# A change to a kernel

A Trainium2 kernel in raw Bass. Each change is traced through the code before it is run; then its result is given, and at the end why.

## The inputs

From the reference program:

~~~python
D_MODEL = 1024
BATCH = 1
SEQ = 1024
DEPTH = 1
CHUNK = 64
CONV_DIM = 512
CONV_WIDTH = 31
SB_HEADS = 8
SB_HEAD_DIM = 64
SB_DIM = SB_HEADS * SB_HEAD_DIM
Q_BLOCK = 128
N_BRANCH = 2
PEER_HEADS = 8
PEER_KEY_DIM = 256
PEER_HALF = PEER_KEY_DIM // 2
N_KEYS = 128
N_EXPERTS = N_KEYS * N_KEYS
PEER_TOPK = 16
TOKEN_BLOCK = 128
LN_EPS = 1e-5
DEEPNORM_ALPHA = (2.0 * DEPTH) ** 0.25
DEEPNORM_BETA = (8.0 * DEPTH) ** -0.25
COL_CONV = 0
COL_Q = COL_CONV + 2 * CONV_DIM
COL_K = COL_Q + SB_DIM
COL_V = COL_K + SB_DIM
COL_GATE = COL_V + SB_DIM
IN_COLS = COL_GATE + N_BRANCH * D_MODEL
kernel_name = "hybrid_conv_stickbreak_peer_deepnorm"
_drawn_inputs = setup_inputs
def setup_inputs(seed: int = 0) -> dict:
    key = jax.random.key(seed)
    ks = jax.random.split(key, 24)
    L, D = DEPTH, D_MODEL
    f32 = jnp.float32
    nrm = lambda k, shape, s: jax.random.normal(k, shape, f32) * s
    x = jax.random.normal(ks[0], (BATCH, SEQ, D), f32)
    w_in = nrm(ks[1], (L, D, IN_COLS), D ** -0.5)
    col_scale = jnp.ones((IN_COLS,), f32).at[COL_V:COL_GATE].set(DEEPNORM_BETA)
    w_in = w_in * col_scale
    b_in = nrm(ks[2], (L, IN_COLS), 0.02)
    conv_w_dw = nrm(ks[3], (L, CONV_WIDTH, CONV_DIM), CONV_WIDTH ** -0.5)
    conv_b_dw = nrm(ks[4], (L, CONV_DIM), 0.02)
    conv_ln_g = 1.0 + nrm(ks[5], (L, CONV_DIM), 0.02)
    conv_ln_b = nrm(ks[6], (L, CONV_DIM), 0.02)
    conv_w_pw2 = nrm(ks[7], (L, CONV_DIM, D), DEEPNORM_BETA * CONV_DIM ** -0.5)
    conv_b_pw2 = nrm(ks[8], (L, D), 0.02)
    sb_w_o = nrm(ks[9], (L, SB_DIM, D), DEEPNORM_BETA * SB_DIM ** -0.5)
    w_out = nrm(ks[10], (L, D, D), DEEPNORM_BETA * D ** -0.5)
    b_out = nrm(ks[11], (L, D), 0.02)
    ln1_g = 1.0 + nrm(ks[12], (L, D), 0.02)
    ln1_b = nrm(ks[13], (L, D), 0.02)
    peer_w_q = nrm(ks[14], (L, D, PEER_HEADS * PEER_KEY_DIM), D ** -0.5)
    peer_keys_1 = nrm(ks[15], (L, PEER_HEADS, N_KEYS, PEER_HALF), PEER_HALF ** -0.5)
    peer_keys_2 = nrm(ks[16], (L, PEER_HEADS, N_KEYS, PEER_HALF), PEER_HALF ** -0.5)
    peer_u = nrm(ks[17], (L, N_EXPERTS, D), D ** -0.5)
    peer_v = nrm(ks[18], (L, N_EXPERTS, D), DEEPNORM_BETA)
    ln2_g = 1.0 + nrm(ks[19], (L, D), 0.02)
    ln2_b = nrm(ks[20], (L, D), 0.02)
    return {"x": x, "w_in": w_in, "b_in": b_in,
            "conv_w_dw": conv_w_dw, "conv_b_dw": conv_b_dw,
            "conv_ln_g": conv_ln_g, "conv_ln_b": conv_ln_b,
            "conv_w_pw2": conv_w_pw2, "conv_b_pw2": conv_b_pw2,
            "sb_w_o": sb_w_o, "w_out": w_out, "b_out": b_out,
            "ln1_g": ln1_g, "ln1_b": ln1_b,
            "peer_w_q": peer_w_q, "peer_keys_1": peer_keys_1, "peer_keys_2": peer_keys_2,
            "peer_u": peer_u, "peer_v": peer_v,
            "ln2_g": ln2_g, "ln2_b": ln2_b}
def setup_inputs(seed=0):
    import zlib
    import numpy as np
    out = dict(_drawn_inputs(seed))
    spreads = {}
    factors = {'b_in': 3.204,
     'conv_b_dw': 3.484,
     'conv_ln_g': 4.199,
     'conv_ln_b': 4.323,
     'conv_b_pw2': 2.834,
     'ln2_g': 2.836,
     'ln2_b': 2.949}
    for name, (base, spread) in spreads.items():
        noise = np.random.default_rng([zlib.crc32(name.encode()), seed]).standard_normal(out[name].shape)
        drawn = base * np.exp(spread * noise) if base else spread * noise
        out[name] = __import__('jax').numpy.asarray(drawn.astype(out[name].dtype))
    for name, factor in factors.items():
        out[name] = (out[name] * factor).astype(out[name].dtype)
    return out
~~~

## The kernel

This version passes the check below. Parts that the changes do not touch are left out, as marked.

~~~python
import math
from contextlib import ExitStack
import concourse.bass as bass
from concourse import mybir
F32 = mybir.dt.float32
F32R = mybir.dt.float32r
BF16 = mybir.dt.bfloat16
U32 = mybir.dt.uint32
ALU = mybir.AluOpType
ACT = mybir.ActivationFunctionType
AX_X = mybir.AxisListType.X
P = 128
D = 1024
S = 1024
KD = D // P
NB = S // P
HALF = 512
# ... lines 18 to 20 left out
PAD = TAPS - 1
HEADS = 8
DH = 64
PAIRS = HEADS // 2
PH = 8
NKEY = 128
TOPK = 16
# ... lines 28 to 32 left out
BLK = 4
QUAD = 32
# ... lines 35 to 43 left out
    def __init__(self, eng, sem, base=0, started=None):
        self.eng, self.sem, self.base, self.n, self.started = eng, sem, base, 0, started
# ... lines 46 to 52 left out
class Again:
    def __init__(self, sem, spent):
        self.sem, self.spent = sem, spent
def wait_again(eng, again, value):
    eng.wait_ge(again.sem, again.spent + value)
# ... lines 58 to 64 left out
DENSE = 2
GB = NB - DENSE
TURNS = GB * PH
STEPS = TOPK // 2
ALONE = 3
# ... lines 70 to 95 left out
SLABS = ([(0, h) for h in range(PH)] + [(0, h) for h in range(ALONE)] + [(1, h) for h in range(PH)]
         + [(1, h) for h in range(ALONE_LATE)])
LATE_SLAB = PH + ALONE
# ... lines 99 to 108 left out
def slab_alone(i):
    return i < ALONE or LATE_SLAB <= i < LATE_SLAB + ALONE_LATE
def slab_blocks(i):
    if slab_alone(i):
        return 0, 1
    return (1, BLK) if PH <= i < LATE_SLAB or i >= LATE_SLAB + PH else (0, BLK)
def slab_in_turn(t):
# ... lines 116 to 135 stand in the diff
          b_out_d, ln1_g_d, ln1_b_d, ln2_g_d, ln2_b_d, g_d, act_d, out_d):
    ctx = ExitStack()
    with ctx:
# ... lines 139 to 141 left out
        def overlay(name, first, last, dt):
            with ExitStack() as below:
                if first:
                    below.enter_context(nc.sbuf_tensor(name + "_below", [P, first * KB], F32))
                return below.enter_context(nc.sbuf_tensor(name, [P, (last - first) * KB], dt))
        arena_low = overlay("arena_low", 0, LOW, F32)
        arena_high = overlay("arena_high", LOW, HIGH, F32)
        x_hi_bytes = overlay("x_hi_bytes", 64, 80, F32R)
        wv_hi_bytes = overlay("wv_hi_bytes", 80, 96, F32R)
# ... lines 151 to 153 left out
        w1_hi_bytes = overlay("w1_hi_bytes", 96, 112, F32R)
# ... lines 155 to 160 stand in the diff
            arena, first = (arena_low, 0) if kib < LOW else (arena_high, LOW)
            flat = arena[:, int((kib - first) * KB):int((kib - first) * KB) + n]
            if len(shape) == 1:
                return flat
            if len(shape) == 2:
                return flat.rearrange("p (a b) -> p a b", b=shape[1])
            return flat.rearrange("p (a b c) -> p a b c", b=shape[1], c=shape[2])
# ... lines 168 to 193 left out
        def split_products(out, w_pair, x_pair, first, last):
            (w_hi, w_lo), (x_hi, x_lo) = w_pair, x_pair
            nc.tensor.matmul(out, w_hi, x_hi, start=first, stop=False)
            nc.tensor.matmul(out, w_hi, x_lo, start=False, stop=False)
            return nc.tensor.matmul(out, w_lo, x_hi, start=False, stop=last)
# ... lines 199 to 215 left out
        ln1_g_bc = [at(56, D), at(168, D)]
# ... lines 217 to 222 stand in the diff
        conv_in_late = [at(192, HALF + 2 * (PAD // 2 + 1)), at(77, HALF + 2 * (PAD // 2 + 1))]
# ... lines 224 to 237 left out
        store = at(160, BLK - 1, PH, 2 * NKEY)
# ... lines 239 to 249 left out
        soft = at(203.25, TOPK)
# ... lines 251 to 264 stand in the diff
        d_onehot = at(25, TOPK, 2 * TOPK)
        d_cand = at(27, TOPK, TOPK)
        picks = at(28, DENSE, 3, P)
        picksT = at(25, DENSE, 3, P)
# ... lines 269 to 297 left out
        iota128 = small("iota128", [P])
# ... lines 299 to 301 left out
        ps = ctx.enter_context(nc.psum_tensor("ps", [P, 8, HALF], F32))
        ps_flat = ps[:, :, :].rearrange("p a b -> p (a b)")
        xT_in = [sem(f"xT_in{k}") for k in range(KD)]
# ... lines 305 to 328 left out
        beta_done = sem("beta_done")
        stick_zero = sem("stick_zero")
        starts_ready = sem("starts_ready")
        stick_done = sem("stick_done")
        att_done = sem("att_done")
# ... lines 334 to 337 left out
        wgate_in = [sem(f"wgate_in{j}") for j in range(2)]
        wbranch_in = [sem(f"wbranch_in{j}") for j in range(4)]
# ... lines 340 to 355 left out
        wout_done = sem("wout_done")
# ... lines 357 to 365 left out
        slab_in = sem("slab_in")
# ... lines 367 to 369 left out
        q_psum = sem("q_psum")
        q_ready = sem("q_ready")
        score_psum = sem("score_psum")
        score_ready = sem("score_ready")
# ... lines 374 to 406 left out
        wconv_in = [sem(f"wconv_in{j}") for j in range(2)]
# ... lines 408 to 422 left out
        branch_late = sem("branch_late")
# ... lines 424 to 430 stand in the diff
        d_step = Again(beta_done, 32)
# ... lines 432 to 434 left out
        picks_turned = Again(v_done, 4)
        picks_ready = Again(v_read, 4)
        hot_ready = Again(att_kq_done, 32)
# ... lines 438 to 448 stand in the diff
        block = ctx.enter_context(nc.Block())
        TOPK_STEPS = 19
        FIRST_STEPS = 22
        def query_bank(i):
# ... lines 453 to 458 stand in the diff
        def rows_at(G):
# ... lines 460 to 466 left out
        def _(sp_eng):
            sp_eng.dma_start(w_ring[:, 0, :, :].rearrange("p a b -> p (a b)"), w_proj_d[0, :, :]).then_inc(w_in[0], 16)
            for k in range(KD):
                sp_eng.dma_start(xT[:, k, :], xT_d[:, k, 0, :]).then_inc(xT_in[k], 16)
# ... lines 471 to 515 left out
            def load_slab(i):
                c, h = SLABS[i]
# ... lines 518 to 523 stand in the diff
            def store_out(pb):
                sp_eng.wait_ge(out_ready, pb + 1)
                sp_eng.dma_start(out_d[row_of(pb):row_of(pb) + P, :], pre2).then_inc(stored, 16)
            def load_w_late(m):
                if m >= 2:
                    sp_eng.wait_ge(branch_late, m - 1)
                sp_eng.dma_start(w_mix_late[m % 2], w_mix_d[m, :, :]).then_inc(wgate_in[m % 2], 16)
            def load_part(i):
# ... lines 532 to 538 left out
                sp_eng.dma_start(w_part[i % 4], src).then_inc(w_in[i % 4], 16)
# ... lines 540 to 598 left out
            load_wout_late(3)
# ... lines 600 to 618 stand in the diff
            def store_g(i):
# ... lines 620 to 661 stand in the diff
                sp_eng.wait_ge(out_ready, GB + 1 + j)
                sp_eng.dma_start(out_d[row_of(GB + j):row_of(GB + j) + P, :], dense_y[j]).then_inc(stored, 16)
            sp_eng.wait_ge(stored, 16 * NB)
        @block.gpsimd
        def _(pool):
# ... lines 667 to 706 left out
        def _(pe):
# ... lines 708 to 849 left out
            def transposes(pb):
# ... lines 851 to 857 left out
                for k in range(KD):
                    last = nc.tensor.transpose(ps_flat[:, bank * HALF + k * P:bank * HALF + (k + 1) * P],
                                               x1[c][:, j, k * P:(k + 1) * P], ident)
# ... lines 861 to 880 stand in the diff
                    pe.wait_ge(q_ready, half + 1)
                    return nc.tensor.matmul(ps[:, 4 + half, 0:NKEY], qT_block[:, half, :], keys[:, hs], start=True, stop=True)
                for half in range(2):
# ... lines 884 to 890 stand in the diff
                        first_scores(0).then_inc(turned_half, 1)
                first_scores(1).then_inc(score_psum, 1)
            def queries_chunk(i, half, k0, k1):
                c, _ = SLABS[i]
                j0, j1 = slab_blocks(i)
# ... lines 896 to 907 stand in the diff
            def scores(i):
                c, _ = SLABS[i]
                j0, j1 = slab_blocks(i)
                pe.wait_ge(q_ready, 2 * i + 2)
                if i >= 1:
                    pe.wait_ge(score_ready, i)
                if i == ALONE:
                    pe.wait_ge(glu_gate_ready, 1)
                elif ALONE < i < LATE_SLAB:
                    pe.wait_ge(glu_late_done, (i - ALONE) // 2 + 1)
                keys = slab[c][:, KD * 2 * P:KD * 2 * P + 2 * NKEY]
                for j in range(j0, j1):
                    for half in range(2):
                        if slab_alone(i):
# ... lines 922 to 928 stand in the diff
            def experts(t, g):
# ... lines 930 to 933 left out
                for turn in range(4):
                    s, h = 2 * g + turn // 2, turn % 2
                    cs = slice(D + h * HALF, D + (h + 1) * HALF)
# ... lines 937 to 1117 left out
            def spread(n):
                if n == 0:
                    pe.wait_ge(rows_in, 64)
                    pe.wait_ge(score_ready, PH)
# ... lines 1122 to 1128 left out
                for h in range(2):
# ... lines 1130 to 1186 stand in the diff
                    for n in range(v_first(v), v_first(v + 1)):
                        v_tile(n)
            def select(t, g):
# ... lines 1190 to 1192 left out
                if slab_alone(i):
# ... lines 1194 to 1199 stand in the diff
                pieces = (0, 3, 6, 9, 12, 16)
# ... lines 1201 to 1237 left out
        def _(act):
# ... lines 1239 to 1278 left out
            def round_w(m):
                act.wait_ge(wgate_in[m % 2], (m // 2 + 1) * 16)
                for g in range(2):
                    nc.scalar.activation(w_hi_r[:, m % 2, g * D:(g + 1) * D], w_gate[:, m % 2, g * D:(g + 1) * D],
                                         ACT.Copy).then_inc(w_rounded, 1)
# ... lines 1284 to 1367 left out
            def x1T_out(pb):
# ... lines 1369 to 1371 left out
                nc.scalar.activation(x1T[:, j, :, :].rearrange("p a b -> p (a b)"),
                                     ps_flat[:, bank * HALF:(bank + 2) * HALF], ACT.Copy).then_inc(x1T_ready, 1)
            def q_block_out(i):
                act.wait_ge(q_psum, 2 * i + 2)
                bank = query_bank(i)
                nc.scalar.activation(qT_block, ps[:, bank:bank + 2, 0:P], ACT.Copy).then_inc(q_ready, 2)
            def q_chunk_out(i, half):
# ... lines 1379 to 1385 stand in the diff
                j0, j1 = slab_blocks(i)
                act.wait_ge(score_psum, i + 1)
                if c == 1 and j1 > 1:
                    act.wait_ge(x1_ready, NB)
# ... lines 1390 to 1400 stand in the diff
                act.wait_ge(shifted, r + 1)
                nc.scalar.activation(soft, soft, ACT.Exp, accum_out=den[:, :]).then_inc(exp_ready, 1)
            def expert_weights(t, g, steps):
                act.wait_ge(dots_done, t * STEPS + g + 1)
                s0 = 2 * g
# ... lines 1406 to 1530 left out
            def dense_act(n):
                c, i = n // CH, n % CH
# ... lines 1533 to 1552 stand in the diff
                    wait_again(act, d_shifted, k + 1)
# ... lines 1554 to 1579 stand in the diff
                    return
                if slab_alone(i):
                    if g == (1 if t == 0 else 6):
                        q_block_out(i)
# ... lines 1584 to 1594 stand in the diff
                bank = row_bank(n)
                nc.scalar.activation(spread_rows[n], ps_flat[:, bank * HALF:(bank + 2) * HALF],
                                     ACT.Copy).then_inc(rows_spread, 1)
            def x1T_out_half(half):
                act.wait_ge(turned_half, half + 1)
                out = x1T[:, 0, CC * half:CC * half + CC, :].rearrange("p a b -> p (a b)")
                last = nc.scalar.activation(out, ps[:, 4 + half, :], ACT.Copy).then_inc(x1T_half, 1)
# ... lines 1602 to 1651 left out
        def _(dve):
# ... lines 1653 to 1951 left out
            def dense_pick(k, part, steps):
# ... lines 1953 to 1964 left out
                if part == 2:
# ... lines 1966 to 1974 left out
                    nc.vector.tensor_scalar(d_soft, d_top_s, d_top_s[:, 0:1], None, ALU.subtract).then_inc(d_shifted.sem, 1)
# ... lines 1976 to 1986 left out
                if part == 4:
                    wait_again(dve, d_exp, k + 1)
                    steps.link(nc.vector.reciprocal(d_rden, d_den))
                    nc.vector.tensor_scalar(picks[:, j, 2, h * TOPK:(h + 1) * TOPK], d_soft, d_rden, None,
# ... lines 1991 to 2003 stand in the diff
            def dense(G):
                k, part = divmod(G - PICK0, PICK_PARTS)
# ... lines 2006 to 2030 stand in the diff
# ... lines 2031 to 2034 left out
                nc.vector.scalar_tensor_tensor(out=conv_in_late[c % 2][:, 0:HALF], in0=ps[:, 6, :], scalar=cols[:, C_A + c:C_A + c + 1],
                                               in1=conv_in_late[c % 2][:, 0:HALF], op0=ALU.add, op1=ALU.mult).then_inc(glu_late_done, 1)
# ... lines 2037 to 2182 left out
def kernel(x, w_in, b_in, conv_w_dw, conv_b_dw, conv_ln_g, conv_ln_b, conv_w_pw2, conv_b_pw2, sb_w_o,
# ... lines 2184 to 2187 left out
    def arr(a):
        return np.asarray(a)[0]
    x2, wi, bi = arr(x)[::-1], arr(w_in), arr(b_in)
    col_q, col_k, col_v, col_g = 1024, 1536, 2048, 2560
    def ktile(w):
        return w.reshape(w.shape[0] // P, P, w.shape[1]).transpose(1, 0, 2)
# ... lines 2194 to 2202 left out
    data = {
# ... lines 2204 to 2207 left out
        "w_mix": np.stack([np.concatenate([slab(wi, col_g + m * P), slab(wi, col_g + D + m * P),
                                           slab(arr(conv_w_pw2), m * P), slab(arr(sb_w_o), m * P)], axis=1)
# ... lines 2210 to 2216 stand in the diff
        "ut": arr(peer_u).reshape(NKEY, NKEY, KD, P).transpose(0, 3, 2, 1).reshape(NKEY, P, D),
# ... lines 2218 to 2234 left out
~~~

## The check

Each version is built for the chip and then run in the instruction-level simulator with its race detector on. The run must end, and the outputs must be finite and agree with the reference within bounds. A version can fail by a data race, a semaphore race, a deadlock, NaN or inf, wrong values, a read of memory that it has not written, or a refusal by the build. The simulator fills memory that was never written with NaN and refuses most reads of bytes that still belong to an earlier tile.

## Change 1, to the kernel above

~~~diff
--- before.py
+++ after.py
@@ -116,20 +116,36 @@
     if t <= LATE_SLAB - 3:
         return t + 2
     return t - 30 + LATE_SLAB if 30 <= t < 30 + PH + ALONE_LATE else None
-U0 = 39 * 8
-U_STEPS, V_STEPS = 41, 31
-PICK0 = 32 * 8
-PICK_PARTS = 5
+U0 = 32 * STEPS
+V_STEPS = 36
+U_STEPS = TURNS * STEPS - U0 - V_STEPS
+PICK0 = 32 * STEPS
+PICK_PARTS = 4
 NT = NKEY
 CH = 8
 GROUPS = DENSE * P // 4
-G_STEP0 = 24
+USLOTS = 6
+VSLOTS = 6
+AHEAD = 2
+HALF_CH = CH // 2
+NQ = NT // HALF_CH
+G_STEP0 = PICK0 + DENSE * PH * PICK_PARTS - U0
+G_STEPS = 24
+KEPT = 2
+def g_first(o):
+    return GROUPS * o // G_STEPS
+def g_full(i):
+    return G_STEP0 + next(o for o in range(1, G_STEPS + 1) if g_first(o) >= GROUPS // 16 * (i + 1))
+def v_chunk(c):
+    return (c - KEPT) % (NT // CH)
+def v_expert(n):
+    return v_chunk(n // CH) * CH + n % CH
 def u_first(s):
     return NT * s // U_STEPS
 def v_first(v):
     return NT * v // V_STEPS
-def w_step(c):
-    return U_STEPS + max(v for v in range(V_STEPS) if v_first(v) <= c * CH) - 1
+def w_step(q):
+    return U_STEPS + max(v for v in range(V_STEPS) if v_first(v) <= q * HALF_CH)
 def dense_head(k):
     return (1 + k // DENSE) % PH
 def build(nc, xT_d, x_d, w_proj_d, w_v_d, w_mix_d, w_out_d, slabs_d, uv_d, ut_d, cols_d, bv_d,
@@ -155,6 +171,7 @@
         x_lo_bytes = overlay("x_lo_bytes", 160, 176, F32R)
         w_lo_bytes = overlay("w_lo_bytes", 0, 16, F32R)
         w_hi2_bytes = overlay("w_hi2_bytes", 48, 64, F32R)
+        v_hi_bytes = overlay("v_hi_bytes", 176, 184, F32R)
         ctx.enter_context(nc.sbuf_tensor("arenas", [P, HIGH * KB], F32))
         def at(kib, *shape):
             n = math.prod(shape)
@@ -217,6 +234,8 @@
         ln1_b_bc = [at(60, D), at(172, D)]
         x1T = at(48, BLK, KD, P)
         slab = [at(64, KD * 2 * P + 2 * NKEY), at(16, KD * 2 * P + 2 * NKEY)]
+        def slab_halves(c):
+            return slab[c][:, 0:KD * 2 * P].rearrange("p (h a b) -> p a h b", a=KD, b=P)
         qT_chunk = [at(73, 2, HALF), at(64, 2, HALF)]
         qT_block = at(78, 2, P)
         xT_part = at(24, KD, HALF)
@@ -251,14 +270,16 @@
         two_eyes = at(203.5, 2 * P)
         ident = two_eyes[:, 0:P]
         quad_eye = at(204.5, QUAD)
-        u_slot = [at(64 + 4 * i, KD, P) for i in range(8)]
-        v_raw = [at(64 + 4 * i, D) for i in range(4)]
-        v_lo_r = [x_hi_bytes[:, i * D:(i + 1) * D] for i in range(4)]
-        v_hi_r = [wv_hi_bytes[:, i * D:(i + 1) * D] for i in range(4)]
+        u_slot = [at(kib, KD, P) for kib in (80, 84, 88, 72, 76, 68)]
+        v_raw = [at(kib, D) for kib in (168, 172, 64, 68, 72, 76)]
+        v_lo_r = ([x_lo_bytes[:, i * D:(i + 1) * D] for i in (2, 3)]
+                  + [x_hi_bytes[:, i * D:(i + 1) * D] for i in range(4)])
+        v_hi_r = ([v_hi_bytes[:, i * D:(i + 1) * D] for i in range(2)]
+                  + [wv_hi_bytes[:, i * D:(i + 1) * D] for i in (3, 0, 1, 2)])
         act_out = [at(8 * i, CH, DENSE * P) for i in range(2)]
-        act_in = [at(8 * i, CH, DENSE * P) for i in range(2)]
-        w_lo_c = [w_lo_bytes[:, i * 2 * D:(i + 1) * 2 * D].rearrange("p (a b) -> p a b", b=DENSE * P) for i in range(2)]
-        w_hi_c = [w_hi2_bytes[:, i * 2 * D:(i + 1) * 2 * D].rearrange("p (a b) -> p a b", b=DENSE * P) for i in range(2)]
+        act_q = [at(4 * i, HALF_CH, DENSE * P) for i in range(4)]
+        w_lo_q = [w_lo_bytes[:, i * D:(i + 1) * D].rearrange("p (a b) -> p a b", b=DENSE * P) for i in range(4)]
+        w_hi_q = [w_hi2_bytes[:, i * D:(i + 1) * D].rearrange("p (a b) -> p a b", b=DENSE * P) for i in range(4)]
         g_in = [at(16 + 8 * i, 16, CH * 16) for i in range(2)]
         g_out = [at(168 + 8 * i, NKEY, 16) for i in range(2)]
         hot = at(16, 2, 4, 2 * P)
@@ -424,7 +445,8 @@
         mix_late_step = sem("mix_late_step")
         mixed_late = sem("mixed_late")
         rows_spread = sem("rows_spread")
-        u_in = [Again(xT_in[i], 32 if i < PAIRS else 16) for i in range(8)]
+        slab_late_in = [Again(wgate_in[i], 16 * KD) for i in range(2)]
+        u_in = [Again(xT_in[i], 32 if i < PAIRS else 16) for i in range(USLOTS)]
         u_used = Again(z_done, 32)
         act_ready = Again(rest_done, 32)
         act_stored = [Again(wout_in[i], 16) for i in range(2)]
@@ -438,11 +460,12 @@
         g_psum = Again(av_done, 16)
         g_read = Again(out_read, 4)
         g_stored = [Again(wv_in, 16), Again(bv_in, 16)]
-        v_in = [Again(wbranch_in[i], 32) for i in range(4)]
+        v_in = [Again(wbranch_in[i], 32) for i in range(4)] + [Again(xT_in[i], 16) for i in (6, 7)]
         v_rounded = Again(gates_done, 16)
         v_lo_done = Again(sigs_ready, 16)
         v_used = Again(branch_done, 8)
-        chunk_in = [Again(wconv_in[i], 64) for i in range(2)]
+        g_loaded = [Again(wconv_in[i], 64) for i in range(2)]
+        act_loaded = [Again(u_in[i].sem, u_in[i].spent + 16 * len(range(i, NT, USLOTS))) for i in range(4)]
         w_mul = Again(mix_step, 8)
         w_high = Again(w_rounded, 24)
         w_low = Again(w_split, 24)
@@ -453,6 +476,14 @@
             return 2 if i < 2 else 4
         def score_bank(i):
             return 5 if slab_alone(i) else 6
+        def beside_u(i):
+            return i >= LATE_SLAB + 2
+        def q_half_bank(i, half):
+            return 4 if beside_u(i) else 4 + half
+        def pair_bank(i, pair):
+            if beside_u(i):
+                return 4 if pair else 7
+            return 6 + pair
         def y_bank(pb):
             return 0
         spread_rows = [ln2_g_bc, ln2_b_bc, b_out_bc[1], ln1_g_bc[1], ln1_b_bc[1]]
@@ -518,6 +549,17 @@
                 if i > 0:
                     sp_eng.wait_ge(score_psum, i)
                 sp_eng.dma_start(slab[c], slabs_d[h, :, :]).then_inc(slab_in, 16)
+            def load_slab_late(i, half):
+                _, h = SLABS[i]
+                if half == 0:
+                    if i > LATE_SLAB:
+                        sp_eng.wait_ge(q_psum, 2 * i - 1)
+                    cs = slice(0, KD * P)
+                else:
+                    if i > LATE_SLAB:
+                        sp_eng.wait_ge(score_psum, i)
+                    cs = slice(KD * P, KD * 2 * P + 2 * NKEY)
+                sp_eng.dma_start(slab[1][:, cs], slabs_d[h, :, cs]).then_inc(slab_late_in[half].sem, 16)
             def load_x(pb):
                 sp_eng.wait_ge(x1_ready, pb)
                 sp_eng.dma_start(x_in[pb // BLK], x_d[row_of(pb):row_of(pb) + P, :]).then_inc(x_loaded, 16)
@@ -600,19 +642,18 @@
             load_x(BLK + 1)
             load_x(BLK + 2)
             sp_eng.wait_ge(wout_done, BLK + 3)
-            load_slab(LATE_SLAB)
+            for half in range(2):
+                load_slab_late(LATE_SLAB, half)
             load_x(BLK + 3)
-            load_slab(LATE_SLAB + 1)
-            load_slab(LATE_SLAB + 2)
-            store_out(3)
-            for i in range(LATE_SLAB + 3, len(SLABS)):
-                load_slab(i)
+            for half in range(2):
+                load_slab_late(LATE_SLAB + 1, half)
             def load_u(n):
                 if n == 0:
-                    sp_eng.wait_ge(score_psum, len(SLABS))
-                if n >= 8:
-                    wait_again(sp_eng, u_used, n - 7)
-                sp_eng.dma_start(u_slot[n % 8].rearrange("p a b -> p (a b)"), ut_d[n, :, :]).then_inc(u_in[n % 8].sem, 16)
+                    sp_eng.wait_ge(score_psum, LATE_SLAB + 1)
+                    sp_eng.wait_ge(wout_done, NB)
+                if n >= USLOTS:
+                    wait_again(sp_eng, u_used, n - USLOTS + 1)
+                sp_eng.dma_start(u_slot[n % USLOTS].rearrange("p a b -> p (a b)"), ut_d[n, :, :]).then_inc(u_in[n % USLOTS].sem, 16)
             def store_act(c):
                 wait_again(sp_eng, act_ready, CH // 2 * (c + 1))
                 sp_eng.dma_start(act_d[c, :, :], act_out[c % 2].rearrange("p a b -> p (a b)")).then_inc(act_stored[c % 2].sem, 16)
@@ -620,42 +661,59 @@
                 wait_again(sp_eng, g_read, 4 * (i + 1))
                 sp_eng.dma_start(g_d[i, :, :], g_out[i % 2].rearrange("p a b -> p (a b)")).then_inc(g_stored[i % 2].sem, 16)
             def load_v(n):
-                if n < 4:
-                    wait_again(sp_eng, u_used, NT - 7 + n)
-                else:
-                    wait_again(sp_eng, v_used, n - 3)
-                sp_eng.dma_start(v_raw[n % 4], uv_d[n * P:(n + 1) * P, D:2 * D]).then_inc(v_in[n % 4].sem, 16)
-            def load_chunk(c):
-                if c == 0:
+                if n == 0:
+                    sp_eng.wait_ge(score_psum, len(SLABS))
+                if n >= VSLOTS:
+                    wait_again(sp_eng, v_used, n - VSLOTS + 1)
+                elif n >= 3:
+                    wait_again(sp_eng, u_used, NT)
+                e = v_expert(n) * P
+                sp_eng.dma_start(v_raw[n % VSLOTS], uv_d[e:e + P, D:2 * D]).then_inc(v_in[n % VSLOTS].sem, 16)
+            def load_g(c, part):
+                if c == 0 and part == 0:
                     for i in range(2):
-                        wait_again(sp_eng, act_stored[i], 16 * NT // CH // 2)
                         wait_again(sp_eng, g_stored[i], 16 * 16 // 2)
                 if c >= 2:
-                    wait_again(sp_eng, v_used, CH * (c - 1))
-                src = g_d[:, :, c * CH * 16:(c + 1) * CH * 16].rearrange("a p b -> p a b")
-                sp_eng.dma_start(g_in[c % 2], src).then_inc(chunk_in[c % 2].sem, 16)
-                sp_eng.dma_start(act_in[c % 2].rearrange("p a b -> p (a b)"), act_d[c, :, :]).then_inc(chunk_in[c % 2].sem, 16)
+                    wait_again(sp_eng, w_mul, 2 * c - 2)
+                bs, e = slice(8 * part, 8 * part + 8), v_chunk(c) * CH * 16
+                src = g_d[bs, :, e:e + CH * 16].rearrange("a p b -> p a b")
+                sp_eng.dma_start(g_in[c % 2][:, bs, :], src).then_inc(g_loaded[c % 2].sem, 16)
+            def load_act(q):
+                if q == 2 * KEPT:
+                    for i in range(2):
+                        wait_again(sp_eng, act_stored[i], 16 * (NT // CH - KEPT) // 2)
+                wait_again(sp_eng, v_used, HALF_CH * (q - 3))
+                hs = slice(q % 2 * HALF_CH * DENSE * P, (q % 2 + 1) * HALF_CH * DENSE * P)
+                sp_eng.dma_start(act_q[q % 4].rearrange("p a b -> p (a b)"),
+                                 act_d[v_chunk(q // 2), :, hs]).then_inc(act_loaded[q % 4].sem, 16)
             for n in range(NT):
                 load_u(n)
+                for i in range(LATE_SLAB + 2, len(SLABS)):
+                    s0 = (i - LATE_SLAB - 3) * STEPS
+                    if n == (USLOTS - 1 if s0 < 0 else u_first(s0 + 2) + USLOTS):
+                        load_slab_late(i, 0)
+                    if n == (USLOTS - 1 if s0 < 0 else u_first(s0 + 7) + USLOTS):
+                        load_slab_late(i, 1)
                 if n % CH == 0 and n >= 2 * CH:
                     store_act(n // CH - 2)
                 for i in range(16):
-                    if n == u_first(G_STEP0 + i + 1) + 8:
+                    if n == u_first(g_full(i)) + USLOTS:
                         store_g(i)
-                if n == u_first(17) + 8:
-                    store_out(BLK)
-            store_act(NT // CH - 2)
+                for pb in (BLK - 1, BLK):
+                    if n == u_first((pb + 2) * PH * STEPS - STEPS * PH - U0 + STEPS + 1) + USLOTS:
+                        store_out(pb)
             for i in range(16):
-                if u_first(G_STEP0 + i + 1) + 8 >= NT:
+                if u_first(g_full(i)) + USLOTS >= NT:
                     store_g(i)
-            for n in range(4):
-                load_v(n)
-            store_act(NT // CH - 1)
-            load_chunk(0)
-            load_chunk(1)
-            for n in range(4, NT):
-                if n % CH == 4 and CH < n < NT - CH:
-                    load_chunk(n // CH + 1)
+            for c in range(2):
+                for part in range(2):
+                    load_g(c, part)
+            for n in range(NT):
+                if n % 4 == 2 and 2 * KEPT <= (n + 6) // 4 < NQ:
+                    load_act((n + 6) // 4)
+                c, o = divmod(n + 11, CH)
+                if o in (0, 4) and 2 <= c < NT // CH:
+                    load_g(c, o // 4)
                 load_v(n)
             store_out(GB - 1)
             for j in range(DENSE):
@@ -861,20 +919,23 @@
                 last.then_inc(x1T_psum, 1)
             def queries_block(i):
                 c, _ = SLABS[i]
-                pe.wait_ge(slab_in, 16 * (i + 1))
-                if c == 1:
+                if c == 0:
+                    pe.wait_ge(slab_in, 16 * (i + 1))
+                else:
+                    for half in range(2):
+                        wait_again(pe, slab_late_in[half], 16 * (i - LATE_SLAB + 1))
                     pe.wait_ge(x1T_ready, BLK + 3)
                     pe.wait_ge(score_ready, i)
-                w = slab[c][:, 0:KD * 2 * P].rearrange("p (a b) -> p a b", b=2 * P)
+                w = slab_halves(c)
                 bank = query_bank(i)
                 for k in range(KD):
                     for half in range(2):
-                        last = nc.tensor.matmul(ps[:, bank + half, 0:P], w[:, k, half * P:(half + 1) * P],
+                        last = nc.tensor.matmul(ps[:, bank + half, 0:P], w[:, k, half, :],
                                                 x1T[:, 0, k, :], start=(k == 0), stop=(k == KD - 1))
                 last.then_inc(q_psum, 2)
             def first_queries():
                 pe.wait_ge(slab_in, 16)
-                w = slab[0][:, 0:KD * 2 * P].rearrange("p (a b) -> p a b", b=2 * P)
+                w = slab_halves(0)
                 keys = slab[0][:, KD * 2 * P:KD * 2 * P + 2 * NKEY]
                 def first_scores(half):
                     hs = slice(half * P, (half + 1) * P)
@@ -884,7 +945,7 @@
                     for k in range(KD):
                         if k % CC == 0:
                             pe.wait_ge(x1T_half, k // CC + 1)
-                        last = nc.tensor.matmul(ps[:, 2 + half, 0:P], w[:, k, half * P:(half + 1) * P],
+                        last = nc.tensor.matmul(ps[:, 2 + half, 0:P], w[:, k, half, :],
                                                 x1T[:, 0, k, :], start=(k == 0), stop=(k == KD - 1))
                     last.then_inc(q_psum, 1)
                     if half == 0:
@@ -896,12 +957,17 @@
                 if k0 == 0 and i == PH:
                     pe.wait_ge(rows_spread, 2)
                 if k0 == 0:
-                    pe.wait_ge(slab_in, 16 * (i + 1))
+                    if c == 0:
+                        pe.wait_ge(slab_in, 16 * (i + 1))
+                    else:
+                        wait_again(pe, slab_late_in[half], 16 * (i - LATE_SLAB + 1))
                     pe.wait_ge(x1T_ready, BLK * (c + 1))
                     pe.wait_ge(score_ready, i)
-                w = slab[c][:, 0:KD * 2 * P].rearrange("p (a b) -> p a b", b=2 * P)
+                    if q_half_bank(i, half) == q_half_bank(i, 0) and half == 1:
+                        pe.wait_ge(q_ready, 2 * i + 1)
+                w = slab_halves(c)
                 for k in range(k0, k1):
-                    last = nc.tensor.matmul(ps[:, 4 + half, j0 * P:j1 * P], w[:, k, half * P:(half + 1) * P],
+                    last = nc.tensor.matmul(ps[:, q_half_bank(i, half), j0 * P:j1 * P], w[:, k, half, :],
                                             x1T[:, j0:j1, k, :], start=(k == 0), stop=(k == KD - 1))
                 if k1 == KD:
                     last.then_inc(q_psum, 1)
@@ -922,7 +988,7 @@
                             q, out = qT_block[:, half, :], ps[:, score_bank(i), half * P:(half + 1) * P]
                         else:
                             o = (j % 2) * 2 * P + half * P
-                            q, out = qT_chunk[c][:, half, j * P:(j + 1) * P], ps[:, 6 + j // 2, o:o + P]
+                            q, out = qT_chunk[c][:, half, j * P:(j + 1) * P], ps[:, pair_bank(i, j // 2), o:o + P]
                         last = nc.tensor.matmul(out, q, keys[:, half * P:(half + 1) * P], start=True, stop=True,
                                                 skip_group_check=True)
                 last.then_inc(score_psum, 1)
@@ -1130,57 +1196,60 @@
                     last = nc.tensor.matmul(ps[:, row_bank(n) + h, :], ones_row[:, :],
                                             spread_rows[n][0:1, h * HALF:(h + 1) * HALF], start=True, stop=True)
                 last.then_inc(rows_psum, 1)
-            def turn_picks():
+            def turn_picks(j):
                 pe.wait_ge(score_ready, len(SLABS))
                 wait_again(pe, picked, DENSE * PH)
-                for i in range(DENSE * 3):
-                    last = nc.tensor.transpose(ps_flat[:, 6 * HALF + i * P:6 * HALF + (i + 1) * P], picks[:, i // 3, i % 3, :], ident)
+                for i in range(3):
+                    last = nc.tensor.transpose(ps[:, (4, 7)[j], i * P:(i + 1) * P], picks[:, j, i, :], ident)
                 last.then_inc(picks_turned.sem, 1)
             def u_tile(n):
                 if n == 0:
-                    pe.wait_ge(q_ready, 2 * len(SLABS))
+                    pe.wait_ge(q_ready, 2 * (LATE_SLAB + 2))
+                    pe.wait_ge(score_ready, LATE_SLAB + 2)
                 if n >= 4 and n % 2 == 0:
                     wait_again(pe, act_ready, n // 2 - 1)
-                wait_again(pe, u_in[n % 8], 16 * (n // 8 + 1))
+                wait_again(pe, u_in[n % USLOTS], 16 * (n // USLOTS + 1))
                 o = n % 2 * 2 * P
                 for k in range(KD):
-                    last = nc.tensor.matmul(ps[:, 4 + n % 4 // 2, o:o + 2 * P], u_slot[n % 8][:, k, :],
+                    last = nc.tensor.matmul(ps[:, 5 + n % 4 // 2, o:o + 2 * P], u_slot[n % USLOTS][:, k, :],
                                             x1T[:, BLK - DENSE:BLK, k, :], start=(k == 0), stop=(k == KD - 1),
                                             skip_group_check=True)
                 last.then_inc(u_used.sem, 1)
             def g_group(i):
                 wait_again(pe, hot_ready, i + 1)
                 if i == 0:
-                    wait_again(pe, picks_ready, 1)
+                    wait_again(pe, picks_ready, DENSE)
                 if i >= 2:
                     wait_again(pe, g_read, i - 1)
                 for q in range(4):
-                    last = nc.tensor.matmul(ps[:, 6 + i % 2, q * P:(q + 1) * P], hot[:, i % 2, q, 0:P],
+                    last = nc.tensor.matmul(ps[:, (4, 7)[i % 2], q * P:(q + 1) * P], hot[:, i % 2, q, 0:P],
                                             hot[:, i % 2, q, P:2 * P], start=True, stop=True, skip_group_check=True)
                 last.then_inc(g_psum.sem, 1)
             def v_tile(n):
                 if n == 0:
                     wait_again(pe, act_ready, NT // 2)
                     wait_again(pe, g_read, GROUPS)
-                if n % CH == 0:
-                    wait_again(pe, w_low, n // CH + 1)
+                q, i = divmod(n, HALF_CH)
+                if i == 0:
+                    wait_again(pe, w_low, q + 1)
                 wait_again(pe, v_lo_done, n + 1)
-                c, i = n // CH, n % CH
                 for j in range(DENSE):
                     js = slice(j * P, (j + 1) * P)
                     for h in range(2):
                         hs = slice(h * HALF, (h + 1) * HALF)
-                        last = split_products(ps[:, 4 + 2 * j + h, :], (w_hi_c[c % 2][:, i, js], w_lo_c[c % 2][:, i, js]),
-                                              (v_hi_r[n % 4][:, hs], v_lo_r[n % 4][:, hs]), n == 0, n == NT - 1)
+                        last = split_products(ps[:, 4 + 2 * j + h, :], (w_hi_q[q % 4][:, i, js], w_lo_q[q % 4][:, i, js]),
+                                              (v_hi_r[n % VSLOTS][:, hs], v_lo_r[n % VSLOTS][:, hs]), n == 0, n == NT - 1)
                 last.then_inc(v_used.sem, 1)
             def dense(s):
                 if s == G_STEP0:
-                    turn_picks()
+                    for j in range(DENSE):
+                        turn_picks(j)
                 if 0 <= s < U_STEPS:
                     for n in range(u_first(s), u_first(s + 1)):
                         u_tile(n)
-                if G_STEP0 <= s < G_STEP0 + 16:
-                    for i in range(4 * (s - G_STEP0), 4 * (s - G_STEP0) + 4):
+                o = s - G_STEP0
+                if 0 <= o < G_STEPS:
+                    for i in range(g_first(o), g_first(o + 1)):
                         g_group(i)
                 v = s - U_STEPS
                 if 0 <= v < V_STEPS:
@@ -1194,6 +1263,12 @@
                     if g == (1 if t == 0 else 6):
                         queries_block(i)
                     if g == (4 if t == 0 else 7):
+                        scores(i)
+                    return
+                if beside_u(i):
+                    for k in {0: (0, 1, 2, 3), 1: (4, 5, 6, 7), 3: (8, 9, 10, 11), 4: (12, 13, 14, 15)}.get(g, ()):
+                        queries_chunk(i, k // KD, k % KD, k % KD + 1)
+                    if g == 6:
                         scores(i)
                     return
                 o = g - 2
@@ -1379,7 +1454,7 @@
                 c, _ = SLABS[i]
                 j0, j1 = slab_blocks(i)
                 act.wait_ge(q_psum, 2 * i + half + 1)
-                nc.scalar.activation(qT_chunk[c][:, half, j0 * P:j1 * P], ps[:, 4 + half, j0 * P:j1 * P],
+                nc.scalar.activation(qT_chunk[c][:, half, j0 * P:j1 * P], ps[:, q_half_bank(i, half), j0 * P:j1 * P],
                                      ACT.Copy).then_inc(q_ready, 1)
             def score_out(i):
                 c, h = SLABS[i]
@@ -1390,11 +1465,11 @@
                 if j0 == 0:
                     r = c * BLK * PH + h
                     act.wait_ge(idx_ready, START + 2 * r)
-                    src = ps[:, score_bank(i), 0:2 * NKEY]
+                    src = ps[:, score_bank(i) if slab_alone(i) else pair_bank(i, 0), 0:2 * NKEY]
                     last = nc.scalar.activation(live, src, ACT.Copy)
                 if j1 > 1:
-                    nc.scalar.activation(store[:, 0, h, :], ps[:, 6, 2 * NKEY:4 * NKEY], ACT.Copy)
-                    last = nc.scalar.activation(store[:, 1:3, h, :], ps[:, 7, :].rearrange("p (a b) -> p a b", b=2 * NKEY),
+                    nc.scalar.activation(store[:, 0, h, :], ps[:, pair_bank(i, 0), 2 * NKEY:4 * NKEY], ACT.Copy)
+                    last = nc.scalar.activation(store[:, 1:3, h, :], ps[:, pair_bank(i, 1), :].rearrange("p (a b) -> p a b", b=2 * NKEY),
                                                 ACT.Copy)
                 last.then_inc(score_ready, 1)
             def soft_exp(r):
@@ -1533,20 +1608,31 @@
                 wait_again(act, u_used, n + 2)
                 if i == 0 and c >= 2:
                     wait_again(act, act_stored[c % 2], 16 * (c // 2))
-                nc.scalar.activation(act_out[c % 2][:, i:i + 2, :].rearrange("p a b -> p (a b)"), ps[:, 4 + n % 4 // 2, :],
+                nc.scalar.activation(act_out[c % 2][:, i:i + 2, :].rearrange("p a b -> p (a b)"), ps[:, 5 + n % 4 // 2, :],
                                      ACT.Gelu).then_inc(act_ready.sem, 1)
             def g_group(i):
                 wait_again(act, g_psum, i + 1)
                 b, q = i // 4, 4 * (i % 4)
                 if i % 4 == 0 and b >= 2:
                     wait_again(act, g_stored[b % 2], 16 * (b // 2))
-                nc.scalar.activation(g_out[b % 2][:, :, q:q + 4], ps[:, 6 + i % 2, :].rearrange("p (t a) -> p a t", a=P),
+                nc.scalar.activation(g_out[b % 2][:, :, q:q + 4], ps[:, (4, 7)[i % 2], :].rearrange("p (t a) -> p a t", a=P),
                                      ACT.Copy).then_inc(g_read.sem, 1)
             def round_v(n):
-                wait_again(act, v_in[n % 4], 16 * (n // 4 + 1))
-                if n < 4:
-                    wait_again(act, u_used, NT - 3 + n)
-                nc.scalar.activation(v_hi_r[n % 4], v_raw[n % 4], ACT.Copy).then_inc(v_rounded.sem, 1)
+                wait_again(act, v_in[n % VSLOTS], 16 * (n // VSLOTS + 1))
+                if n == 3:
+                    wait_again(act, u_used, NT)
+                if n >= VSLOTS:
+                    wait_again(act, v_used, n - VSLOTS + 1)
+                nc.scalar.activation(v_hi_r[n % VSLOTS], v_raw[n % VSLOTS], ACT.Copy).then_inc(v_rounded.sem, 1)
+            def round_w(q):
+                wait_again(act, w_mul, q + 1)
+                if q == 0:
+                    act.wait_ge(q_ready, 2 * len(SLABS))
+                if q == 2:
+                    wait_again(act, u_used, NT)
+                if q >= 4:
+                    wait_again(act, v_used, HALF_CH * (q - 3))
+                nc.scalar.activation(w_hi_q[q % 4], act_q[q % 4], ACT.Copy).then_inc(w_high.sem, 1)
             def dense(G):
                 k, part = divmod(G - PICK0, PICK_PARTS)
                 if 0 <= k < DENSE * PH and part == 3:
@@ -1554,26 +1640,25 @@
                     nc.scalar.activation(d_soft, d_soft, ACT.Exp, accum_out=d_den).then_inc(d_exp.sem, 1)
                 s = G - U0
                 if s == G_STEP0:
-                    wait_again(act, picks_turned, 1)
-                    nc.scalar.activation(picksT.rearrange("p a b c -> p (a b c)"), ps_flat[:, 6 * HALF:6 * HALF + DENSE * 3 * P],
-                                         ACT.Copy).then_inc(picks_ready.sem, 1)
+                    for j in range(DENSE):
+                        wait_again(act, picks_turned, j + 1)
+                        nc.scalar.activation(picksT[:, j, :, :].rearrange("p b c -> p (b c)"), ps[:, (4, 7)[j], 0:3 * P],
+                                             ACT.Copy).then_inc(picks_ready.sem, 1)
                 if 0 <= s < U_STEPS:
                     for n in range(u_first(s), u_first(s + 1)):
                         if n % 2 == 1:
                             dense_act(n - 1)
-                if G_STEP0 <= s < G_STEP0 + 16:
-                    for i in range(4 * (s - G_STEP0), 4 * (s - G_STEP0) + 4):
+                o = s - G_STEP0
+                if 0 <= o < G_STEPS:
+                    for i in range(g_first(o), g_first(o + 1)):
                         g_group(i)
                 v = s - U_STEPS
                 if -1 <= v < V_STEPS:
-                    for n in range(v_first(v) + 2 if v >= 0 else 0, min(v_first(v + 1) + 2, NT)):
+                    for n in range(v_first(v) + AHEAD if v >= 0 else 0, min(v_first(v + 1) + AHEAD, NT)):
                         round_v(n)
-                for c in range(NT // CH):
-                    if s == w_step(c):
-                        wait_again(act, w_mul, c + 1)
-                        if c == 0:
-                            wait_again(act, u_used, NT)
-                        nc.scalar.activation(w_hi_c[c % 2], act_in[c % 2], ACT.Copy).then_inc(w_high.sem, 1)
+                for q in range(NQ):
+                    if s == w_step(q) - 2:
+                        round_w(q)
             def select(t, g):
                 i = slab_in_turn(t)
                 if i is None:
@@ -1584,11 +1669,11 @@
                     if g == (4 if t == 0 else 7):
                         score_out(i)
                     return
-                if g == 5:
+                if g == (2 if beside_u(i) else 5):
                     q_chunk_out(i, 0)
-                if g == 6:
+                if g == (5 if beside_u(i) else 6):
                     q_chunk_out(i, 1)
-                if g == 7:
+                if g == (6 if beside_u(i) else 7):
                     score_out(i)
             def spread_out(n):
                 act.wait_ge(rows_psum, n + 1)
@@ -1991,13 +2076,15 @@
                                             ALU.mult).then_inc(picked.sem, 1)
             def hot_group(i):
                 if i == 0:
-                    wait_again(dve, picks_ready, 1)
+                    wait_again(dve, picks_ready, DENSE)
                 if i >= 2:
                     wait_again(dve, g_psum, i - 1)
                 j = i // (P // 4)
+                t0 = 4 * i - j * P
+                nc.vector.tensor_tensor(hot[:, i % 2, :, 0:P], iota128[:, :].unsqueeze(1).to_broadcast([P, 4, P]),
+                                        picksT[:, j, 1, t0:t0 + 4].unsqueeze(2).to_broadcast([P, 4, P]), ALU.is_equal)
                 for q in range(4):
-                    t = 4 * i + q - j * P
-                    nc.vector.tensor_scalar(hot[:, i % 2, q, 0:P], iota128[:, :], picksT[:, j, 1, t:t + 1], None, ALU.is_equal)
+                    t = t0 + q
                     last = nc.vector.tensor_scalar(hot[:, i % 2, q, P:2 * P], iota128[:, :], picksT[:, j, 0, t:t + 1],
                                                    picksT[:, j, 2, t:t + 1], ALU.is_equal, ALU.mult)
                 last.then_inc(hot_ready.sem, 1)
@@ -2006,25 +2093,33 @@
                 if 0 <= k < DENSE * PH:
                     dense_pick(k, part, pick_steps)
                 s = G - U0
-                if G_STEP0 <= s < G_STEP0 + 16:
-                    for i in range(4 * (s - G_STEP0), 4 * (s - G_STEP0) + 4):
+                o = s - G_STEP0
+                if 0 <= o < G_STEPS:
+                    for i in range(g_first(o), g_first(o + 1)):
                         hot_group(i)
-                now = [c for c in range(NT // CH) if s == w_step(c)]
-                for c in now:
-                    wait_again(dve, chunk_in[c % 2], 32 * (c // 2 + 1))
-                    a = act_in[c % 2].rearrange("p i (b t) -> p i b t", t=16)
-                    nc.vector.tensor_tensor(a, a, g_in[c % 2].rearrange("p b (i t) -> p i b t", t=16),
-                                            ALU.mult).then_inc(w_mul.sem, 1)
+                for q in range(NQ):
+                    if s == w_step(q) - 1:
+                        wait_again(dve, w_high, q + 1)
+                        nc.vector.tensor_tensor(w_lo_q[q % 4], act_q[q % 4], w_hi_q[q % 4].bitcast(F32),
+                                                ALU.subtract).then_inc(w_low.sem, 1)
                 v = s - U_STEPS
                 if -1 <= v < V_STEPS:
-                    for n in range(v_first(v) + 2 if v >= 0 else 0, min(v_first(v + 1) + 2, NT)):
+                    for n in range(v_first(v) + AHEAD if v >= 0 else 0, min(v_first(v + 1) + AHEAD, NT)):
                         wait_again(dve, v_rounded, n + 1)
-                        nc.vector.tensor_tensor(v_lo_r[n % 4], v_raw[n % 4], v_hi_r[n % 4].bitcast(F32),
+                        nc.vector.tensor_tensor(v_lo_r[n % VSLOTS], v_raw[n % VSLOTS], v_hi_r[n % VSLOTS].bitcast(F32),
                                                 ALU.subtract).then_inc(v_lo_done.sem, 1)
-                for c in now:
-                    wait_again(dve, w_high, c + 1)
-                    nc.vector.tensor_tensor(w_lo_c[c % 2], act_in[c % 2], w_hi_c[c % 2].bitcast(F32),
-                                            ALU.subtract).then_inc(w_low.sem, 1)
+                for q in range(NQ):
+                    if s == w_step(q) - 2:
+                        c = q // 2
+                        if q < 2 * KEPT:
+                            wait_again(dve, act_ready, (NT - KEPT * CH + HALF_CH * (q + 1)) // 2)
+                        else:
+                            wait_again(dve, act_loaded[q % 4], 16 * (q // 4))
+                        wait_again(dve, g_loaded[c % 2], 32 * (c // 2 + 1))
+                        a = act_q[q % 4].rearrange("p i (b t) -> p i b t", t=16)
+                        g4 = g_in[c % 2].rearrange("p b (i t) -> p i b t", t=16)
+                        nc.vector.tensor_tensor(a, a, g4[:, q % 2 * HALF_CH:(q % 2 + 1) * HALF_CH, :, :],
+                                                ALU.mult).then_inc(w_mul.sem, 1)
             def late_glu(c):
                 if c >= 2:
                     dve.wait_ge(conv_late_done, c - 1)
@@ -2210,7 +2305,7 @@
                            for m in range(KD)]),
         "w_out": ktile(arr(w_out)),
         "slabs": np.concatenate([
-            ktile(arr(peer_w_q)).reshape(P, KD, PH, 2 * P).transpose(2, 0, 1, 3).reshape(PH, P, KD * 2 * P),
+            ktile(arr(peer_w_q)).reshape(P, KD, PH, 2, P).transpose(2, 0, 3, 1, 4).reshape(PH, P, KD * 2 * P),
             np.stack([arr(peer_keys_1), arr(peer_keys_2)], axis=1).transpose(0, 3, 1, 2).reshape(PH, P, 2 * NKEY)],
             axis=2),
         "uv": np.concatenate([arr(peer_u), arr(peer_v)], axis=1),
~~~

### Trace

1. The diff, in order.
- Constants: `U0` becomes 256, `PICK0` stays 256, `V_STEPS` becomes 36, `U_STEPS` derived, `PICK_PARTS` 5 to 4, six u and six v slots, `G_STEP0` derived, G groups over 24 steps, chunk order rotated by `KEPT`, weights by half chunk.
- Memory: `v_hi_bytes` at 176 to 184, new `u_slot`, `v_raw`, `v_lo_r`, `v_hi_r`, `act_q`, `w_lo_q`, `w_hi_q`.
- Semaphores: `slab_late_in`, `g_loaded`, `act_loaded`, two more `v_in`, shorter `u_in`.
- Banks: u tiles in 5 and 6, G groups in 4 and 7, late queries in 4, late scores in 7 and 4.
- Sync queue: late slabs loaded by halves, reordered u, v, g and act loads and stores.
- PE: `slab_halves`, new `turn_picks(j)`, `u_tile`, `g_group`, `v_tile`, `select`.
- ACT: matching banks, `round_v`, `round_w`, two picksT copies.
- DVE: `hot_group` with one four-row compare, weights split into multiply and subtract. Host: slab columns laid out by half.

2. Step numbers. `GB` = 6, so `TURNS` = 48, `STEPS` = 8, 384 steps in all. `U0` = 256, `U_STEPS` = 384 - 256 - 36 = 92. `G_STEP0` = 256 + 2*8*4 - 256 = 64, and the groups run s = 64 to 87, inside the u phase. `g_first(24)` = 64, so all `GROUPS` = 64 are issued. These counts close.

3. Slab layout. Host: (P, KD, PH, 2, P) transposed (2, 0, 3, 1, 4) gives (PH, P, 2, KD, P). Device: `"p (h a b) -> p a h b"` with a = KD. `w[:, k, half, :]` is then k-tile k of that half. Half 0 occupies columns 0 to 1023, which `load_slab_late(i, 0)` moves, and half 1 plus the keys follow. Values agree.

4. Late slabs. `slab_in_turn(30)` is 11 = `LATE_SLAB`; turn 32 gives 13, the first `beside_u`. For 13, `queries_chunk` half 0 waits `slab_late_in[0]` >= 48 above base, its third load. Does a second load overwrite while half 0 of slab 12 is read? `wait_ge(q_psum, 2 * i - 1)` for i = 13 is 25, reached after half 0 of slab 12. The keys part waits `score_psum` >= 13. One load per half is in flight at a time, since each follows PE work that waited on the earlier one. Closed.

5. Bank 4 in a `beside_u` slab: half 0 writes it, ACT copies at g = 2, half 1 waits `q_ready` >= 2i + 1 before its first matmul at g = 3, ACT copies it at g = 5, and `scores` waits `q_ready` >= 2i + 2 before pair 1 goes to bank 4. The next half 0 waits `score_ready` >= i. Bank 7 receives only pair 0. U tiles use 5 and 6, whose earlier users are covered by `q_ready` 26 and `score_ready` 13 at n = 0. Closed on the printed lines.

6. Memory of u slots: 80, 84, 88, 72, 76, 68, each 4 KiB, covers 68 to 92. `slab[0]` at 64 to 82 has been done since the early phase, and `qT_chunk[1]` at 64 is 4 KiB, ending at 68. `qT_block` at 78 belongs to alone slabs; a slab with index 19 or more uses `(1, BLK)` through `slab_blocks`, not `slab_alone`, so nothing rewrites it once slab 11 is scored. `load_u(0)` waits `score_psum` >= 12 and `wout_done` >= 8. Consistent.

7. V slots: `v_raw` 0 to 2 at 168, 172, 64. The raw and lo views share bytes: `x_lo_bytes` starts at 160, so index 2 is 168 and index 3 is 172; `x_hi_bytes` at 64 gives 64, 68, 72, 76. Hi views are 176, 180, then 92, 80, 84, 88. Does 92 collide with u slot 88 to 92? No. `round_v(3)` waits `u_used` for all 128 tiles before 80 is written. But `g_out` lies at 168 to 184 and loads of v wait `score_psum` only at n = 0: are the G stores finished? `load_v(0)` follows `load_g(0, 0)` on the same queue, which waits `g_stored[i]` >= 128 for both. Closed.

8. G path, working back from PE. `turn_picks(j)` has, before its first transpose, `wait_again(pe, picked, DENSE * PH)`, i.e. 16 increments. The printed incrementer is in `dense_pick`: `if part == 4:` / `wait_again(dve, d_exp, k + 1)` / reciprocal / `nc.vector.tensor_scalar(picks[:, j, 2, ...` ending in `ALU.mult).then_inc(picked.sem, 1)`. No hunk edits that branch; the last line of it appears as context in the diff.

9. Which parts are called now? DVE does `k, part = divmod(G - PICK0, PICK_PARTS)` with `PICK_PARTS = 4`. G = 256: (0, 0). G = 257: (0, 1). G = 258: (0, 2), which increments `d_shifted`. G = 259: (0, 3), when ACT takes its exp. G = 260: (1, 0). Middle, G = 290: (8, 2). Last, G = 319: (15, 3). Part 4 never occurs, whereas with 5 parts G = 260 was (0, 4).

10. Could another line supply it? `if part == 2:` and `if part == 4:` stand at the function's own body indentation, so no printed loop wraps them. Some lines of `dense_pick` are left out, and none printed rebinds `part`. On the printed lines `picked` gains 0 increments out of 16, and `picks[:, j, 2, :]` is not written.

11. Consequence at s = 64 (G = 320): PE stops in `turn_picks(0)` before its first transpose. ACT's `wait_again(act, picks_turned, 1)` is not met. DVE's `hot_group(0)` waits `picks_ready` >= 2 and stops. Sync then blocks on `u_used` or a G store. No engine in this chain can supply the missing increments, so the stop holds on every schedule.

12. Can something fail sooner? Dropping part 4 drops the `d_exp` wait. DVE's part 2 for k = 1 at G = 262 writes `d_soft`, which ACT's exp for k = 0 at G = 259 reads and writes. Is that ordered? Only through other DVE waits on ACT in steps 260 to 262; the deciding lines are left out. This race is possible, the stop is certain.

13. The new compare in `hot_group` broadcasts both inputs to [128, 4, 128] in SBUF on the Vector engine, legal in form. The act reuse for q = 0 to 3 reads bytes 0 to 16 KiB, where chunks 14 and 15 sit in `act_out`, matching `v_chunk(0)` = 14. Sound.

14. Weighing: most of the rearrangement holds. The part count of four leaves the finishing branch of every pick unreachable, so the wait for 16 `picked` increments is expected never to be met. A data race on `d_soft` ranks second. The forecast is a hang.

Verdict before the run: it deadlocks (chance of passing: 6 in 100).

### Result

The version failed with a data race.

~~~text
RaceCondition: Single-core race (core 0)
WRITE(arena_low) without proper synchronization with prior op WRITE(arena_low) which is Activation instruction #1839, but this WRITE is only synchronized with Activation instructions through #1833.
Prior Instruction I-18163 : ACT Activation wait:S[stick_done]>=34 out=[dt.float32@arena_low_set+7984:[[24576, 128], [1, 16]], dt.float32@arena_low_set+8000:[[24576, 128], [1, 1]]] in=[dt.float32@arena_low_set+7984:[[24576, 128], [1, 16]], 0, 1, 0] func=ActivationFunctionType.Exp  update:S[att_done]++1
Current Instruction I-24467 : DVE TensorScalarPtr wait:S[beta_done]>=88 out=[dt.float32@arena_low_set+7984:[[24576, 128], [1, 16]]] in=[dt.float32@arena_low_set+7968:[[24576, 128], [1, 16]], dt.float32@arena_low_set+7968:[[24576, 128], [1, 1]]] op0=AluOpType.subtract reverse0=False op1=AluOpType.bypass reverse1=False apply_transpose=False is_tensor_scalar_addr=False is_scalar_tensor_tensor=False is_tensor_tensor_scan=False negate_second_output=False  update:S[stick_done]++1
~~~

## Trying a fix

Steps 9 and 12 found it: the message's TensorScalarPtr (`stick_done`++) rewrites `d_soft` after Exp #1839 (`att_done`++), synchronized only through #1833. The repair must restore the finishing branch before the next pick; part 0 keeps four-step spacing and the old call order, with step 320 finishing pick 15.

~~~diff
--- before.py
+++ after.py
@@ -2091,4 +2091,6 @@
             def dense(G):
                 k, part = divmod(G - PICK0, PICK_PARTS)
+                if part == 0 and 1 <= k <= DENSE * PH:
+                    dense_pick(k - 1, 4, pick_steps)
                 if 0 <= k < DENSE * PH:
                     dense_pick(k, part, pick_steps)
~~~

Each finish now waits for its `d_exp` before the next pick rewrites `d_soft`, and it supplies all 16 `picked` increments. The finish at G = 320 precedes `hot_group(0)`, so `turn_picks` can proceed without a cycle. The call order inside `dense_pick` is that of the passing kernel. The main risk is a second fault in the rearranged banks, slots or half-chunk loads, which the early stop hid; that remains substantial. Chance of passing: 72 in 100.

The patched version passed the check.

The run confirms that the patched version orders the picks and ends; it was not run on a chip. The patch cures the fault: the finishing branch runs for all 16 picks, with its `d_exp` wait, its write to `picks` and its `picked` increment. Four-step spacing stays, and nothing of the change is given up. A call at part 3, after the pick's own part 3 work, might be another place; whether it is free of a cycle of waits rests on lines left out. No hunk was tested alone.

## Why change 1 failed

The deciding rule is the message's own: a write needs proper synchronization that orders it after another engine's prior write to the same bytes; here a semaphore wait has to give it. The architecture page of the Trainium skill agrees that engines synchronize only through semaphores. Before the change, `wait_again(dve, d_exp, k + 1)` in part 4 gave that order. A chip would be harmed too: the overwrite is unordered, and PE's wait for 16 `picked` increments would hang it.

The trace in hindsight. Step 14 went wrong, resting on step 12. Steps 8 to 10 had the lost branch, and step 12 named the right kind of pair on `d_soft`, but called the race "possible, the stop is certain" because other waits might order it. No printed line gave such cover, so nothing printed supported step 14 in ranking the race second. The other waits are in lines left out; the message settles the reported pair, since the write is ordered only after Activation #1833 and the Exp is #1839. The `d_exp` wait was the one printed guard, and 15 later picks reuse `d_soft` before G = 320. PE's wait comes only at G = 320, so the unguarded writes come first in program order. The checker reports missing order, not bad timing.

The hang of step 11 follows from the printed lines but was not run, since the race ended the run first. The patched version does not have it: part 0 of the next pick, or G = 320 for the last, makes each of the 16 part 4 calls.

Step 6 also misstated `slab[0]` as "64 to 82": 2304 floats are 9 KiB, so it ends at 73. Its verdict does not turn on that.

To carry over. When a change shortens a step count that selects branches, list the waits and increments in each branch no longer reached. A lost wait on a buffer reused every round is likely reported before a lost increment whose waiter comes after all the rounds.
